# A change to a kernel

A Trainium2 kernel in Tile. Each change is traced through the code before it is run; then its result is given, and at the end why.

## The inputs

From the reference program:

~~~python
D_MODEL = 1024
BATCH = 1
SEQ = 512
DEPTH = 1
N_META = 16
HEAD_DIM = 64
SWA_Q_HEADS = D_MODEL // (2 * HEAD_DIM)
SWA_KV_HEADS = max(SWA_Q_HEADS // 4, 1)
SWA_GROUP = SWA_Q_HEADS // SWA_KV_HEADS
FOX_HEADS = D_MODEL // (2 * HEAD_DIM)
SWA_Q_W = SWA_Q_HEADS * HEAD_DIM
SWA_KV_W = SWA_KV_HEADS * HEAD_DIM
FOX_W = FOX_HEADS * HEAD_DIM
D_MIX = SWA_Q_W + FOX_W
OFF_QA = SWA_Q_W
OFF_KA = OFF_QA + SWA_KV_W
OFF_VA = OFF_KA + SWA_KV_W
OFF_QB = OFF_VA + FOX_W
OFF_KB = OFF_QB + FOX_W
OFF_VB = OFF_KB + FOX_W
D_PROJ = OFF_VB + FOX_HEADS
WINDOW = 128
BLOCK = 128
N_BUCKETS = 32
MAX_DISTANCE = 128
D_FF = -(-8 * D_MODEL // (3 * 256)) * 256
EPS = 1e-6
NEG_INF = -1e30
CHUNK = 64
A_HEADS = 8
A_DK = 128
A_DV = 128
A_QK = A_HEADS * A_DK
A_V = A_HEADS * A_DV
CONV_W = 4
CONV_CH = 2 * A_QK + A_V
B_HEADS = 8
B_DK = 128
B_DV = 128
B_K = B_HEADS * B_DK
B_V = B_HEADS * B_DV
IN_SPLITS = (A_QK, A_QK, A_V, A_HEADS, A_HEADS, A_V, B_K, B_V, B_K, B_V, D_MODEL, D_MODEL)
def setup_inputs(seed=0):
    out = dict(first_inputs(seed))
    for name, value in second_inputs(seed + 1).items():
        if name != "x":
            out[name + "_2"] = value
    return out
def setup_inputs(seed=0):
    import zlib
    import numpy as np
    out = dict(_drawn_inputs(seed))
    spreads = {}
    factors = {'sinks': 8.0,
     'norm1_2': 4.811,
     'a_onorm_2': 19.729,
     'b_lower_bound_2': 31.036,
     'b_onorm_2': 64.0,
     'norm2_2': 30.224,
     'final_norm_2': 8.08}
    for name, (base, spread) in spreads.items():
        noise = np.random.default_rng([zlib.crc32(name.encode()), seed]).standard_normal(out[name].shape)
        drawn = base * np.exp(spread * noise) if base else spread * noise
        out[name] = jnp.asarray(drawn.astype(out[name].dtype))
    for name, factor in factors.items():
        out[name] = (out[name] * factor).astype(out[name].dtype)
    return out
~~~

## The kernel

This version passes the check below. Parts that the changes do not touch are left out, as marked.

~~~python
from contextlib import ExitStack
import numpy as np
import concourse.bass as bass
import concourse.tile as tile
from concourse import mybir
from concourse._compat import with_exitstack
F32 = mybir.dt.float32
F32R = mybir.dt.float32r
BF16 = mybir.dt.bfloat16
I32 = mybir.dt.int32
U32 = mybir.dt.uint32
U8 = mybir.dt.uint8
AF = mybir.ActivationFunctionType
OP = mybir.AluOpType
AX = mybir.AxisListType
PSUM = bass.MemoryType.PSUM
P = 128
T = 512
NB = 4
D = 1024
KC = 8
NM = 16
TE = T + NM
# ... lines 24 to 49 left out
PROJ1 = [("qa", 0), ("qa", 1), ("qb", 0), ("kb", 0), ("qb", 1), ("kb", 1), ("qa", 2), ("qa", 3), ("qb", 2), ("kb", 2), ("qb", 3), ("kb", 3)]
# ... lines 51 to 138 left out
def act(n, table=None):
    return ("A", 190 + n * 0.833, table) if table else ("A", 190 + n * 0.833)
def vec(n):
    return ("D", 70 + n / 0.96)
def pool(n):
    return ("G", 120 + 2 * n)
pool_ = pool
def mm32(n, k=1):
    return ("P", k * 1.68 * max(n, 128))
def mm32h(m, k=1):
    return ("P", k * 1.68 * m)
def mmr(n, k=3):
    return ("P", k * 0.425 * n)
# ... lines 152 to 158 left out
class Stream:
    def __init__(self, b):
        self.b, self.items, self.raw, self.out = b, [], {}, {}
    def add(self, key, src, w, eng="D"):
        self.items.append((key, src, w, eng))
    def loads(self):
        b = self.b
        for key, src, w, _ in self.items:
            yield "acq", "raw"
            self.raw[key] = b.t(b.wp, [P, 1024], F32, tag="raw", bufs=RAW)[:, :w]
            b.nc.sync.dma_start(self.raw[key], src)
            yield "spawn", g_dma(P * w * 4, ("raw", key))
    def splits(self):
        b = self.b
        for key, src, w, eng in self.items:
# ... lines 174 to 178 left out
            b.nc.scalar.copy(hi, raw)
            yield vec(w) if eng == "D" else pool(w)
            (b.nc.vector if eng == "D" else b.nc.gpsimd).tensor_sub(lo, raw, hi.bitcast(F32))
# ... lines 182 to 186 left out
class Builder:
    def __init__(self, ctx, tc, ins, outs, dump=None):
# ... lines 189 to 194 left out
        self.ps = ctx.enter_context(tc.tile_pool(name="ps", bufs=8, space=PSUM, reuse_waits="tile"))
# ... lines 196 to 199 left out
        self.d.tokens(raw=RAW, w=WBUF, pj=2, m=6, hg=0)
# ... lines 201 to 211 left out
    def pool(self, stack, name, bufs=1, side=None):
        return stack.enter_context(self.tc.tile_pool(name=name, bufs=bufs, side=side, reuse_waits="tile"))
# ... lines 214 to 219 left out
    def bank(self):
        return self.t(self.ps, [P, 512], F32, tag="bk")
# ... lines 222 to 237 left out
    def weights(self, upto):
        i, add = self.i, self.W.add
        if upto in (1, 99):
            for ci in range(2):
                for k0, n in V1:
                    add(("v", ci, k0), i["w_in_v"][ci][:, 320 * k0:320 * (k0 + n)], 320 * n, "G" if ci == 0 else "D")
            add("f", i["w_in_f"], 64)
            add("ka", i["w_in_s"][4], D)
            for nm, j in PROJ1:
                add((nm, j), i["w_in_s"][j + {"qa": 0, "qb": 5, "kb": 9}[nm]], D)
# ... lines 248 to 276 left out
    def split(self, raw, hi, lo):
        self.nc.scalar.copy(hi, raw)
# ... lines 279 to 289 left out
    def g_mm(self, hT, w, ps):
        nc = self.nc
        for kc in range(0, KC, 2):
            yield mmr(sum(c for _, _, c in ps), 6)
            for k in (kc, kc + 1):
                a = [t_[:, k * P:(k + 1) * P] for t_ in w]
                for p, o, c in ps:
# ... lines 297 to 323 left out
    def rsqrt(self, out, ss, n, part=None):
        nc, np_ = self.nc, ss.shape[0]
        v = self.t(self.sm, [P, 2], F32, tag="rsq")[:np_]
        ev = self.uid("rsq")
        def g_half():
            yield vec(1)
            if part is None:
                nc.vector.tensor_scalar(v[:, 0:1], ss, -0.5 / n, -0.5 * EPS, OP.mult, OP.add)
            else:
                nc.vector.scalar_tensor_tensor(v[:, 0:1], ss, -0.5 / n, part[:, 1:2], OP.mult, OP.add)
# ... lines 334 to 336 left out
        nc.scalar.activation(out, ss, AF.Ln, scale=1.0 / n, bias=self.eps[:np_] if part is None else part[:, 0:1])
        yield act(1, "le")
        nc.scalar.activation(out, out, AF.Exp, scale=-0.5)
        yield "wait", ev
        yield vec(250)
        nc.vector.scalar_tensor_tensor(v[:, 1:2], out, v[:, 0:1], out, OP.mult, OP.mult)
        nc.vector.scalar_tensor_tensor(out, v[:, 1:2], 1.5, out, OP.add, OP.mult)
    def rs_part(self, part, ss, n):
        yield vec(100)
        self.nc.vector.tensor_scalar(part[:, 0:1], ss, 1.0 / n, EPS, OP.mult, OP.add)
        self.nc.vector.tensor_scalar(part[:, 1:2], ss, -0.5 / n, -0.5 * EPS, OP.mult, OP.add)
    def g_part(self, eng, fn, n, ev):
        yield {"A": act, "D": vec, "G": pool}[eng](n)
        fn({"A": self.nc.scalar, "D": self.nc.vector, "G": self.nc.gpsimd}[eng])
        yield "set", ev
    def g_norm(self, pool_, xb, grow, hT, c0, ev, bufs, np_=P, keep=None, eng="D", free=None, part=None):
# ... lines 353 to 363 left out
            yield "spawn", self.g_part("G", lambda e: e.tensor_mul(y[:, 512:], xb[:, 512:], g2), 512, (ev, "xg"))
# ... lines 365 to 370 left out
        if eng == "G":
            yield "wait", (ev, "xg")
            second = lambda e: e.activation(y[:, 512:], y[:, 512:], AF.Copy, scale=ss[:, 1:2])
        else:
            second = lambda e: e.scalar_tensor_tensor(y[:, 512:], xb[:, 512:], ss[:, 1:2], g2, OP.mult, OP.mult)
        yield "spawn", self.g_part("A" if eng == "G" else "D", second, 512, (ev, "y")), 1
        yield vec(512)
        nc.vector.scalar_tensor_tensor(y[:, :512], xb[:, :512], ss[:, 1:2], grow[:np_, :512], OP.mult, OP.mult)
        for half in range(2):
# ... lines 380 to 383 left out
            yield "acq", "pj"
# ... lines 385 to 390 left out
            nc.scalar.copy(h, p)
            yield vec(4 * np_)
            nc.vector.tensor_sub(l, p, h.bitcast(F32))
            yield "rel", "pj"
        yield "set", ev
    def row(self, pool, name, n=D):
        src = self.i[name]
        tl = pool.tile([P, n], F32, name="row_" + name, tag="row_" + name)
        self.nc.sync.dma_start(tl, bass.AP(tensor=src.tensor, offset=src.offset, ap=[[0, P], [1, n]]))
        return tl
    def g_out_proj(self, name, act, c0, n, outs, free=None):
        def mm(p, c, b, wt, u):
            self.mm3(p, act(c, b), [t_[:, u * 512:(u + 1) * 512] for t_ in wt], c == c0, c == c0 + n - 1)
        for half in range(2):
            ps, held = [None] * NB, []
            for c, k in chunk_pairs(c0, n):
                wt = yield from self.W.get((name, half, c))
                if half and c >= c0 + n - 2 * HELD:
                    held.append((c, k, wt))
                    continue
                for u in range(k):
                    yield "wait", (name, c + u)
                    for b in range(NB):
                        if ps[b] is None:
                            yield "acq", "m"
                            ps[b] = self.bank()
                        yield mmr(512)
                        mm(ps[b], c + u, b, wt, u)
                yield "rel", "w"
            for b in range(NB):
                for c, k, wt in held:
                    yield mmr(512, 3 * k)
                    for u in range(k):
                        mm(ps[b], c + u, b, wt, u)
                    if b == NB - 1:
                        yield "rel", "w"
                yield "spawn", outs[half](b, ps[b]), 2 + BP * b
        yield "set", (name, "done")
    def residual(self, pool, post, src, pre, hT, ev, part=None):
# ... lines 430 to 434 left out
        def half_in(b, p, half):
            c = slice(half * 512, (half + 1) * 512)
# ... lines 437 to 456 left out
        def half0(b, p):
            yield ("A", 0, "le")
# ... lines 459 to 462 left out
        def fetch(b):
            xo[b] = self.t(pool, [P, D], F32, tag="pres", bufs=2)
            yield "dma", 4 * P * D
            nc.sync.dma_start(xo[b], src(b))
            yield "set", (ev, "src", b)
        def done(b, p):
# ... lines 469 to 471 left out
            yield "wait", (ev, "src", b)
# ... lines 473 to 476 left out
            def add(e, c):
                e.scalar_tensor_tensor(o[:, c], y[:, b, c], ss[:, b, 4:5], o[:, c], OP.mult, OP.add)
                nc.sync.dma_start(self.xd[:, b, c], o[:, c])
            yield "spawn", self.g_part("D", lambda e: add(e, slice(512, D)), 512, ((ev, b), "o"))
            yield vec(512)
            add(nc.vector, slice(0, 512))
# ... lines 483 to 485 left out
            if b < 2:
                if b:
                    yield "wait", (ev, "src", 2)
                yield from fetch(b + 2)
        return half0, done
    def g_evac(self, eng, fn, n, tag, ev=None):
        yield act(n) if eng == "A" else vec(n)
        fn()
        if tag:
            yield "rel", tag
        if ev:
            yield "set", ev
    def log1pexp_neg_abs(self, pool_, z, np_, n, tag):
        nc = self.nc
        tl = lambda s: self.t(pool_, [np_, n], F32, tag=tag + s, bufs=1)
        e, u, c, l = tl("e"), tl("u"), tl("c"), tl("l")
        yield vec(n)
        nc.vector.scalar_tensor_tensor(e, z, -1.0, z, OP.mult, OP.max)
        yield act(n, "le")
        nc.scalar.activation(e, e, AF.Exp, scale=-1.0)
        yield vec(2 * n)
        nc.vector.tensor_scalar(u, e, 1.0, None, OP.add)
        nc.vector.scalar_tensor_tensor(c, u, -1.0, e, OP.add, OP.subtract)
# ... lines 509 to 515 left out
    def block1(self, s2):
# ... lines 517 to 520 left out
        with ExitStack() as s1:
# ... lines 522 to 534 left out
            def part(c, p):
                yield act(T)
                nc.scalar.copy(mh[0][:, c, :], p)
# ... lines 538 to 543 left out
            d.add(self.move("m", "pj", 2), 0)
# ... lines 545 to 552 left out
        with ExitStack() as s1:
# ... lines 554 to 557 left out
            keep = lambda half: lambda b, p: self.g_evac("A", lambda: nc.scalar.copy(part[:, b, half * 512:(half + 1) * 512], p), 512, "m")
# ... lines 559 to 568 left out
    def g_ffn(self, hT, ff):
        nc, i = self.nc, self.i
        at = {}
        def g_ff(j):
# ... lines 573 to 585 left out
            nc.scalar.copy(hi, sg)
# ... lines 587 to 604 left out
                yield "rel", "ff"
    def attention(self, mix, xin):
        nc, tc, i, d = self.nc, self.tc, self.i, self.d
        with ExitStack() as sa:
            d.tokens(xb=XB)
            pa = self.pool(sa, "b1a")
            tl = lambda shape, name, dt=F32: pa.tile(shape, dt, name=name, tag=name)
            fz = tl([8, TE], "fz")
            hT = self.normed(TE)
            with ExitStack() as sx:
                px = self.pool(sx, "b1x")
                rows = []
                def grow():
                    if not rows:
                        rows.append(self.row(px, "ln_pre_mix"))
                    return rows[0]
# ... lines 621 to 628 stand in the diff
                vm = tl([64, 3, 256], "vm")
                cmask = tl([P, P], "cmask", BF16)
                nc.gpsimd.memset(cmask, 0.0)
                nc.gpsimd.affine_select(out=cmask, in_=cmask, compare_op=OP.is_ge, fill=NEG, base=0, pattern=[[-1, P]], channel_multiplier=1)
                def fill():
                    yield "wait", ("n1", 3)
                    for t_, v_ in ((vm, 0.0), (qb[64:66], 1.0), (kb[64:66], 1.0)):
                        yield pool(1700)
                        nc.gpsimd.memset(t_, v_)
                    yield "set", "filled"
                d.add(fill(), 6)
                d.add(self.W.splits(), 6)
                d.add(self.W.loads(), 7)
                d.add(self.g_proj1(hT, fz, qa, ka, qb, kb, v, vm), 5)
                for b in range(NB + 1):
                    d.run(until=("n1", b))
            with ExitStack() as s:
                d.add(self.g_forget(self.pool(s, "b1f"), fz, qb, kb), 2)
                self.aw = pw = self.pool(s, "swa")
                sink = pw.tile([P, 2, 2, 2], F32, name="sink", tag="sink")
                src = i["sinks_p"]
                nc.sync.dma_start(sink.rearrange("p a b c -> p (a b c)"), bass.AP(tensor=src.tensor, offset=src.offset, ap=[[0, P], [1, 8]]))
                d.tokens(att=ATT, bias=5, ssc=4, fsc=3, two=1, pT=4)
                d.add(self.g_swa(sink.rearrange("p a b c -> p a (b c)"), qa, ka, v, vm, mix), 3)
                d.add(self.g_fox(cmask, qb, kb, v, vm, mix), 4)
# ... lines 654 to 657 left out
    def g_load_norm(self, pool_, src, grow, hT, c0, np_, ev, keep=None, put=None):
# ... lines 659 to 661 left out
        self.nc.sync.dma_start(xb, src)
# ... lines 663 to 667 left out
        yield from self.g_norm(pool_, xb, g, hT, c0, ev, 2, np_, keep, free="xb")
    def g_proj1(self, hT, fz, qa, ka, qb, kb, v, vm):
        nc, i, W = self.nc, self.i, self.W
        HS = ((0, NM + 2 * P), (NM + 2 * P, 2 * P))
        blk = lambda b: (P, NM + b * P) if b < NB else (NM, 0)
        def part(w, k0, n, b, ps, ci):
            np_, c0 = blk(b)
            yield "wait", ("n1", b)
            if ps[b] is None:
                yield "acq", "m"
                ps[b] = self.bank()
            yield mmr(320, 3 * n)
            for u in range(n):
                kc = k0 + u
                self.mm3(ps[b][:np_, :320], [t_[:, kc, c0:c0 + np_] for t_ in hT],
                         [t_[:, u * 320:(u + 1) * 320] for t_ in w], kc == 0, kc == KC - 1)
        for ci in range(2):
            ps, ws = [None] * (NB + 1), {}
            if ci == 0:
                for b in range(NB - 1):
                    for k0, n in V1:
                        if k0 not in ws:
                            ws[k0] = yield from W.get(("v", ci, k0))
                        yield from part(ws[k0], k0, n, b, ps, ci)
            for k0, n in V1:
                w = ws.get(k0) or (yield from W.get(("v", ci, k0)))
                for b in range(NB + 1) if ci else (NB - 1, NB):
                    yield from part(w, k0, n, b, ps, ci)
                yield "rel", "w"
            for b in range(NB + 1):
                np_ = P if b < NB else NM
                yield "spawn", self.g_evac("D", lambda b=b, ci=ci, np_=np_, p=ps[b]: nc.vector.tensor_copy(
# ... lines 700 to 704 left out
        for u, (o, c) in enumerate(HS):
            yield "acq", "pj"
            p = self.bank()[:8, :c]
            yield mmr(c, 24)
            for kc in range(KC):
                self.mm3(p, [t_[:, kc * 8:(kc + 1) * 8] for t_ in w], [h[:, kc, o:o + c] for h in hT], kc == 0, kc == KC - 1)
            yield "spawn", self.g_evac("A", lambda p=p, o=o, c=c: nc.scalar.activation(fz[:, o:o + c], p, AF.Identity, bias=bf), c, "pj",
                                       ("fz", u)), 2
        yield "rel", "w"
        def halves(k):
            w = yield from W.get(k)
            yield "acq", "pj"
            yield "acq", "pj"
            ps = [self.bank() for _ in HS]
            yield from self.g_mm(hT, w, [(p[:, :c], o, c) for p, (o, c) in zip(ps, HS)])
            yield "rel", "w"
            return ps
        for k in ["ka"] + [(nm, j) for nm, j in PROJ1]:
# ... lines 723 to 739 stand in the diff
                ps = yield from halves(k)
                for u, (o, c) in enumerate(HS):
                    def evk(p=ps[u], j=j, o=o, c=c):
                        for hf in range(2):
                            nc.vector.tensor_copy(kb[0:64, 2 * j + hf, o:o + c], p[64 * hf:64 * hf + 64, :c])
                    yield "spawn", self.g_evac("D", evk, 2 * c, "pj", ("kb", j, u)), 2
                continue
            w = yield from W.get(k)
            yield "acq", "pj"
            p = self.bank()
# ... lines 750 to 762 stand in the diff
        yield "wait", "filled"
        yield "dma", 10000
        for g in range(3):
            for hh in range(4):
                c = 64 * (hh % 2) if g == 0 else P + 256 * (g - 1) + 64 * hh
                self.nc.sync.dma_start(vm[NM * hh:NM * (hh + 1), g, 64 * hh:64 * hh + 64], v[:NM, NB, c:c + 64])
        yield "set", "vm"
    def g_forget(self, pg, fz, qb, kb):
        nc = self.nc
        for u in range(2):
            yield "wait", ("fz", u)
        l, (e, cum, ncum) = yield from self.log1pexp_neg_abs(pg, fz, 8, TE, "ls")
        yield vec(5 * TE)
        nc.vector.scalar_tensor_tensor(fz, fz, 0.0, l, OP.min, OP.subtract)
        nc.vector.tensor_tensor_scan(cum, self.one[:8, :].to_broadcast([8, TE]), fz, 0.0, OP.mult, OP.add)
        nc.vector.tensor_scalar(ncum, cum, -1.0, None, OP.mult)
# ... lines 779 to 781 left out
        nc.sync.dma_start(qb[64:65, :, :], cum[:, NM:])
        nc.sync.dma_start(kb[65:66, :, :], ncum)
        yield "set", ("cum",)
    def g_heads(self, ev, g, b, heads, v, vm, mix, sink=None):
# ... lines 786 to 789 left out
        pm = self.t(pw, [P, 4, NM], F32, tag="pm", bufs=ATT + 1)
        begun = []
        yield "fork", [f(st, pm, (po[:, 64 * hh:64 * hh + 64], begun)) for hh, f in enumerate(heads)]
# ... lines 793 to 798 left out
        nc.scalar.copy(mT, p)
        yield "rel", "m"
        yield vec(300)
        if sink is not None:
            nc.vector.tensor_add(st[:, 3], sink, st[:, 0])
            yield act(4, "le")
            nc.scalar.activation(st[:, 2], st[:, 3], AF.Exp)
            yield vec(100)
        if sink is not None or b == NB - 1:
            nc.vector.tensor_add(st[:, 1], st[:, 1], st[:, 2])
        nc.vector.reciprocal(st[:, 4], st[:, 1])
        yield "wait", "vm"
        yield mm32(256)
        nc.tensor.matmul(po, mT, vm, start=False, stop=True)
        yield vec(256)
        nc.vector.tensor_tensor(mix.rearrange("p (h c) -> p h c", c=64), po.rearrange("p (h c) -> p h c", c=64),
                                st[:, 4, :, None].to_broadcast([P, 4, 64]), OP.mult)
        yield "rel", "m"
        yield "rel", "att"
# ... lines 818 to 825 stand in the diff
            bt = []
            for hh in range(4):
                yield "wait", ("qa", 2 * g + hh // 2)
                yield "acq", "bias"
                t_ = self.t(self.aw, [P, 416], F32, tag="bias", bufs=5)
                bt.append(t_)
                yield "dma", P * 416 * 4
                nc.sync.dma_start(t_, i["swa_bias"][4 * (hh % 2) + 2 * g + hh // 2])
            for b in range(NB):
                yield "acq", "att"
                heads = [lambda st, pm, po, hh=hh, b=b, g=g: self.g_swa1(bt[hh], b, g, hh, qa, ka, v, sink, st, pm, po) for hh in range(4)]
                yield "spawn", self.g_heads("swa", g, b, heads, v, vm[:, 0], mix[:, b, 256 * g:256 * g + 256], sink[:, g])
            for hh in range(4):
                for b in range(NB):
                    yield "wait", ("swb", g, hh, b)
                yield "rel", "bias"
    def g_swa1(self, bt, b, g, hh, qa, ka, v, sink, st, pm, po):
        nc, pw = self.nc, self.aw
        k0 = 64 * (hh % 2)
        w = 2 * P if b else P
# ... lines 846 to 853 stand in the diff
        nc.vector.tensor_add(sc[:, :n], ps[:, :n], bt[:, :272] if b else bt[:, 272:416])
        nc.vector.reduce_max(st[:, 0, hh:hh + 1], sc[:, :n], axis=AX.X)
        nc.vector.tensor_scalar(st[:, 0, hh:hh + 1], st[:, 0, hh:hh + 1], sink[:, g, hh:hh + 1], -1.0, OP.max, OP.mult)
        yield "rel", "m"
        yield "set", ("swb", g, hh, b)
        yield act(n, "le")
        nc.scalar.activation(sc[:, :n], sc[:, :n], AF.Exp, bias=st[:, 0, hh:hh + 1], accum_out=st[:, 1, hh:hh + 1])
        yield from self.g_pv(sc, NM, w // P, "ssc", v, b + 1 - w // P, slice(k0, k0 + 64), pm[:, hh], po, "A")
    def g_pv(self, sc, c0, nb, tok, v, b0, vc, pm, po, eng):
        nc = self.nc
        yield pool(NM)
        nc.gpsimd.tensor_copy(pm, sc[:, :NM])
        yield "acq", "m"
        p = self.bank()
        yield mmt(nb)
        for j in range(nb):
# ... lines 870 to 873 left out
        if eng == "A":
            yield act(nb * P)
            nc.scalar.copy(pT, p[:, :nb * P])
# ... lines 877 to 885 left out
    def g_fox(self, cmask, qb, kb, v, vm, mix):
# ... lines 887 to 889 left out
        for g in range(2):
            for j in (2 * g, 2 * g + 1):
                yield "wait", ("qb", j)
                for u in range(2):
                    yield "wait", ("kb", j, u)
            for b in range(NB):
                yield "acq", "att"
                heads = [lambda st, pm, po, hh=hh, b=b, g=g: self.g_fox1(cmask, b, 4 * g + hh, hh, qb, kb, v, st, pm, po) for hh in range(4)]
                yield "spawn", self.g_heads("fox", g, b, heads, v, vm[:, 1 + g], mix[:, b, 512 + 256 * g:768 + 256 * g])
    def g_fox1(self, cmask, b, h, hh, qb, kb, v, st, pm, po):
        nc, pw = self.nc, self.aw
        n = NM + P * (b + 1)
        q = qb[:, h, b * P:(b + 1) * P]
# ... lines 903 to 908 left out
        parts = [(banks[0], 0, n - P), (banks[1], n - P, P)] if two else [(banks[0], 0, n)]
        yield mm32(n, 1 + two * 0.1)
        for u, (p, o, c) in enumerate(parts):
            own = u == len(parts) - 1
# ... lines 913 to 916 left out
        for u, (p, o, c) in enumerate(parts):
            nc.vector.reduce_max(st[:, u * 3, hh:hh + 1], p[:, :c], axis=AX.X, negate=True)
        if two:
            nc.vector.tensor_tensor(st[:, 0, hh:hh + 1], st[:, 0, hh:hh + 1], st[:, 3, hh:hh + 1], OP.min)
# ... lines 921 to 923 left out
        for u, (p, o, c) in enumerate(parts):
            nc.scalar.activation(sc[:, o:o + c], p[:, :c], AF.Exp, bias=st[:, 0, hh:hh + 1], accum_out=st[:, 1 + u, hh:hh + 1])
# ... lines 926 to 929 left out
        yield from self.g_pv(sc, NM, b + 1, "fsc", v, 0, slice(P + 64 * h, P + 64 * h + 64), pm[:, hh], po, "AD"[h % 2])
    def block2_setup(self, s):
        nc, i = self.nc, self.i
        k = self.b2 = self.pool(s, "b2")
        tl = lambda shape, name, dt=F32: k.tile(shape, dt, name=name, tag=name)
# ... lines 935 to 955 left out
        idb = self.ident[:64, None, :].to_broadcast([64, NB, P])
# ... lines 957 to 965 left out
    def g_gates(self, hT):
        nc, i, k = self.nc, self.i, self.b2
        tl = lambda shape, name, dt=F32: k.tile(shape, dt, name=name, tag=name)
# ... lines 969 to 983 left out
        nc.vector.tensor_scalar(self.lb1, self.lb, -1.0, 1.0, OP.mult, OP.add)
        nc.vector.tensor_scalar(al, al, -1.0, None, OP.mult)
# ... lines 986 to 990 left out
        nc.vector.tensor_add(z, p[:, :, 8:16], dtb[:, None, :].to_broadcast([P, NB, 8]))
# ... lines 992 to 998 left out
        nc.vector.tensor_mul(la, z, al[:, None, :].to_broadcast([P, NB, 8]))
# ... lines 1000 to 1004 left out
        yield mm32(P, 3)
# ... lines 1006 to 1019 left out
        yield mm32(P, 4)
# ... lines 1021 to 1027 left out
    def block2_begin(self):
        self.front, self.gate = {}, {}
        self.d.tokens(nr=1, hnr=1, gt=2, **{"f" + nm: self.bufs(nm) for nm in self.NAMES})
        self.d.add(self.g_proj2(self.hT), 8)
    NAMES = ("q", "k", "v", "ga", "f", "bq", "gb", "vT")
    def bufs(self, nm):
        return 1 if nm == "vT" else 3 if nm in FR3 else 2
    def g_proj2(self, hT):
# ... lines 1036 to 1039 left out
        yield from self.g_tiles(hT, keys[:3], "pj", "n3", out)
# ... lines 1041 to 1043 left out
        yield mmr(T, 24)
# ... lines 1045 to 1048 left out
        yield from self.g_tiles(hT, keys[3:], "pj", "n3", out, 0)
        keys = [("gate", j, u) for j in range(KC) for u in range(2)]
        names = iter(self.NAMES[:7] * 2 + ("vT", "sig"))
        for k in keys:
            nm = next(names)
            yield "acq", "gt" if nm == "sig" else "f" + nm
            w = yield from self.W.get(k)
            yield "acq", "pj"
# ... lines 1057 to 1059 left out
            yield "spawn", self.g_gate(k, nm, p), 2
        yield "set", "proj2"
    def g_ba(self, p):
# ... lines 1063 to 1065 left out
        nc.scalar.copy(s, p[:16, :])
# ... lines 1067 to 1072 left out
    def g_gate(self, k, nm, p):
        g = self.gate[k[1:]] = self.t(self.pf, [P, T], F32, tag="fr" + nm if nm != "sig" else nm, bufs=2 if nm == "sig" else self.bufs(nm))
        yield act(T, "sig")
        self.nc.scalar.activation(g, p, AF.Sigmoid)
        yield "rel", "pj"
        yield "set", k
    def g_front(self, h, j, p, tag):
        nc = self.nc
        nm = self.NAMES[j]
        yield "wait", "heads"
        yield "acq", "f" + nm
        fr = self.front.setdefault(h, {})
        c = fr[nm] = self.t(self.pf, [P, T], F32, tag="fr" + nm, bufs=self.bufs(nm))
        if j < 3:
            cw = self.cw[:, 8 * j + h, :]
            yield act(T)
            nc.scalar.activation(c, p, AF.Copy, scale=cw[:, 3:4])
            for s in range(1, 4):
                yield vec(T)
                nc.vector.scalar_tensor_tensor(c[:, s:], p[:, :T - s], cw[:, 3 - s:4 - s], c[:, s:], OP.mult, OP.add)
        else:
            yield act(T)
            nc.scalar.copy(c, p)
        yield "rel", tag
        yield "set", (h, nm) if nm == "vT" else (h, nm, "raw")
        if nm == "gb":
            for nm2 in self.NAMES[:7]:
                yield "wait", (h, nm2, "raw")
            for nm2 in ("k", "q", "f", "bq", "v", "ga", "gb"):
                c2 = fr[nm2]
                if nm2 in ("f", "gb"):
                    yield act(T, "sig")
                    nc.scalar.activation(c2, c2, AF.Sigmoid)
                    yield "set", (h, nm2)
                else:
# ... lines 1108 to 1110 left out
                    nc.scalar.activation(sg, c2, AF.Sigmoid)
                    yield "spawn", self.g_mul(c2, sg, (h, nm2)), 3
# ... lines 1113 to 1117 left out
    def g_finish(self, pool_, o, gain, gate, tag, done, ev, qs):
# ... lines 1119 to 1126 left out
        nc.scalar.copy(hi, sq)
# ... lines 1128 to 1131 left out
        yield mmr(T, 2)
# ... lines 1133 to 1135 left out
        nc.scalar.activation(sq, p, AF.Ln, bias=self.eps2, scale=1.0 / P)
        yield "rel", "m"
        yield act(T, "le")
        nc.scalar.activation(sq, sq, AF.Exp, scale=-0.5)
        yield vec(T)
        nc.vector.scalar_tensor_tensor(sq, o, gain, sq, OP.mult, OP.mult)
# ... lines 1142 to 1146 left out
        for t_ in done:
            yield "rel", t_
        yield "set", ev
    def g_finish_tok(self, pool_, o, gain, gate, done, ev):
# ... lines 1151 to 1156 left out
        nc.scalar.activation(st[:, 1], st[:, 0], AF.Ln, bias=self.eps, scale=1.0 / P)
        yield act(4, "le")
        nc.scalar.activation(st[:, 1], st[:, 1], AF.Exp, scale=-0.5)
        yield vec(T)
        nc.vector.tensor_tensor(on, o, st[:, 1, :, None].to_broadcast([P, NB, P]), OP.mult)
# ... lines 1162 to 1170 left out
        nc.vector.scalar_tensor_tensor(out, p, gain, gate, OP.mult, OP.mult)
        yield "rel", "hg"
        for t_ in done:
# ... lines 1174 to 1179 left out
    def take_second(self, t_, p, lv, m):
        s = 1 << lv
        sh = [m, NB, 64 // s, s]
        mk = self.second(self.lvT[:m, lv, :], s)[:, None].to_broadcast(sh)
# ... lines 1184 to 1193 left out
    def g_decay(self, pool_, h):
        nc, R = self.nc, self.gd[h]
        tl = lambda tag, shape=(P, T), dt=F32, **kw: self.t(pool_, list(shape), dt, tag=tag, **kw)
        blk = lambda t_, b: t_[:, b * P:(b + 1) * P]
        lg = [tl("lg" + u, dt=F32R) for u in "hl"]
        for t_, l in zip(lg, self.las):
            yield pool(2 * T)
            nc.gpsimd.tensor_mul(t_.rearrange("p (b c) -> p b c", b=NB), self.m_gt[:, None, :].to_broadcast([P, NB, P]),
                                 l.bitcast(F32)[:, :, h, None].to_broadcast([P, NB, P]))
        yield "acq", "m"
        p = self.bank()
        yield mmr(T, 1)
        nc.tensor.matmul(p, self.sel[:, h:h + 1].to_broadcast([64, P]), self.hl, start=True, stop=True)
# ... lines 1207 to 1210 left out
        if h:
            for nm in ("cn", "aq"):
                yield "wait", (h - 1, nm)
        yield "acq", "m"
        p = self.bank()
        yield mmr(T)
# ... lines 1217 to 1230 left out
        nc.scalar.copy(du, p)
        yield "rel", "m"
        yield "set", (h, "decay")
    def g_keys(self, pool_, h):
        nc, R = self.nc, self.gd[h]
        tl = lambda tag, shape=(P, T), dt=F32, **kw: self.t(pool_, list(shape), dt, tag=tag, **kw)
# ... lines 1237 to 1253 left out
        nc.scalar.activation(st[:, 2], st[:, 1], AF.Exp, scale=-0.5)
        yield vec(250)
        nc.vector.tensor_mul(st[:, 4], self.beta[:, :, h], st[:, 2])
        nc.vector.scalar_tensor_tensor(st[:, 5], st[:, 4], -1.0, st[:, 2], OP.mult, OP.mult)
        nc.vector.tensor_mul(st[:, 3], self.dbt[:, :, h], st[:, 5])
        yield "set", (h, "st")
        for b in range(NB):
            yield act(P)
            nc.scalar.activation(blk(kdc, b), blk(p, b), AF.Copy, scale=self.kd[:, b, h:h + 1])
        yield "rel", "m"
        yield "set", (h, "keys")
    def g_gdn1(self, pool_, h):
        nc = self.nc
        tl = lambda tag, shape=(P, T), dt=F32, **kw: self.t(pool_, list(shape), dt, tag=tag, **kw)
        blk = lambda t_, b: t_[:, b * P:(b + 1) * P]
        v4 = lambda t_: t_.rearrange("p (b c) -> p b c", b=NB)
        for nm in ("decay", "st", "q", "v"):
            yield "wait", (h, nm)
# ... lines 1272 to 1276 left out
        def g_cn():
            yield "acq", "m"
            p = self.bank()
            yield mm32(P, 4)
# ... lines 1281 to 1283 left out
            for b in range(NB):
                yield vec(P)
                nc.vector.scalar_tensor_tensor(blk(cn, b), blk(p, b), R["st"][:, 5, b:b + 1], blk(R["dl"], b), OP.mult, OP.mult)
# ... lines 1287 to 1289 left out
        def g_qk():
            yield "acq", "m"
            p = self.bank()
            yield mm32(P, 4)
# ... lines 1294 to 1303 left out
            nc.scalar.activation(q, q, AF.Square, scale=float(P * EPS ** 0.5))
        def g_tok():
# ... lines 1306 to 1312 left out
            for b in range(NB):
                yield act(P)
                nc.scalar.activation(blk(vb, b), blk(p, b), AF.Copy, scale=R["st"][:, 4, b:b + 1])
            yield "rel", "m"
        def g_inverse():
# ... lines 1318 to 1320 left out
            nc.gpsimd.tensor_copy(v4(invT), self.ident[:, None, :].to_broadcast([P, NB, P]))
# ... lines 1322 to 1329 left out
            nc.vector.copy_predicated(v4(invT), self.lvT[:, 0, None, :].to_broadcast([P, NB, P]), v4(p))
            yield "rel", "m"
            for lv in range(1, 7):
# ... lines 1333 to 1348 left out
                nc.scalar.copy(v4(inv)[:m, :, :w], v4(pi)[:m, :, :w])
# ... lines 1350 to 1361 left out
                nc.scalar.copy(xt[:m], px[:m, :256])
# ... lines 1363 to 1385 left out
        for b in range(NB):
# ... lines 1387 to 1389 left out
            if S is not None:
                yield mm32(P)
# ... lines 1392 to 1396 left out
                nc.vector.scalar_tensor_tensor(r2, p[:, :P], R["st"][:, 3, b:b + 1], r, OP.mult, OP.add)
                r = r2
                yield mm32(P)
                nc.tensor.matmul(blk(po, b), S, blk(R["db"], b), start=True, stop=False)
            yield mm32(P)
# ... lines 1402 to 1404 left out
            nc.scalar.copy(vn, p[:, P:2 * P])
            if b < NB - 1:
                pS = p[:, 256:384]
                yield mm32(P)
                nc.tensor.matmul(pS, blk(R["kdc"], b), vn, start=True, stop=True)
            yield mm32(P)
            nc.tensor.matmul(blk(po, b), vn, blk(R["aq"], b), start=S is None, stop=True)
            if b < NB - 1:
# ... lines 1413 to 1416 left out
                else:
                    nc.vector.scalar_tensor_tensor(S2, S, self.gl[:, b, h:h + 1], pS, OP.mult, OP.add)
# ... lines 1419 to 1423 left out
    def g_hgrn(self, pool_):
        yield "wait", "gates"
        for h in range(8):
            for nm in ("f", "bq", "vT"):
                yield "wait", (h, nm)
            yield from self.g_hgrn1(pool_, h)
    def g_hgrn1(self, pool_, h):
        nc = self.nc
        tl = lambda tag, shape=(P, T), dt=F32, **kw: self.t(pool_, list(shape), dt, tag=tag, **kw)
# ... lines 1433 to 1437 left out
        pv = self.bank()
        yield mmt(4)
        for b in range(NB):
            nc.tensor.transpose(blk(pv, b), blk(fr["vT"], b), self.ident)
# ... lines 1442 to 1444 left out
        nc.scalar.copy(vtok, pv)
        yield "rel", "hg"
        yield vec(T)
        nc.vector.tensor_scalar(f, f, self.lb1[:, h:h + 1], self.lb[:, h:h + 1], OP.mult, OP.add)
        k, q = tl("k"), tl("q")
        yield vec(T)
        nc.vector.tensor_scalar(k, f, -1.0, 1.0, OP.mult, OP.add)
# ... lines 1452 to 1457 left out
        def g_take(pa, lv, m):
            if lv < 0:
                yield vec(T)
                nc.vector.copy_predicated(v4(aT), self.lvT[:, 7, None, :].to_broadcast([P, NB, P]), v4(pa))
# ... lines 1462 to 1466 left out
        for lv in range(-1, 7):
# ... lines 1468 to 1471 left out
            yield mm32h(m, 4) if lv >= 0 else mm32(P, 4)
# ... lines 1473 to 1478 left out
            if lv < 0:
                yield "rel", "fbq"
                continue
# ... lines 1482 to 1486 left out
            nc.vector.tensor_mul(qv[:, :, 1, :], qv[:, :, 1, :], Fv[:, :, 0:1].to_broadcast(sh))
            nc.vector.tensor_mul(kv[:, :, 0, :], kv[:, :, 0, :], Fv[:, :, 1:2].to_broadcast(sh))
# ... lines 1489 to 1500 left out
        nc.scalar.copy(kt, p[:, :3 * P])
# ... lines 1502 to 1504 left out
        yield mm32(P, 3)
# ... lines 1506 to 1510 left out
        for b in range(1, NB - 1):
            nc.vector.scalar_tensor_tensor(blk(S, b), blk(S, b - 1), F[:, b:b + 1], blk(p, b), OP.mult, OP.add)
# ... lines 1513 to 1517 left out
        yield mm32(P, 2 * NB - 1)
# ... lines 1519 to 1525 left out
    def block2(self):
        nc, tc, i, d = self.nc, self.tc, self.i, self.d
        with ExitStack() as s1:
# ... lines 1529 to 1541 left out
            def g_split():
                for n, (o, (_, u, h)) in enumerate(self.outs):
# ... lines 1544 to 1547 left out
                    nc.scalar.copy(hi, o)
# ... lines 1549 to 1565 left out
    def wo2_outs(self):
        nc, r = self.nc, {}
        def half0(b, p):
            yield ("A", 0, "le")
# ... lines 1570 to 1599 left out
    def g_branch(self, oh, ol, m2):
        for j in range(KC):
            for u in range(2):
# ... lines 1603 to 1605 left out
                for kc in range(KC):
                    yield "wait", ("os", u, kc)
                    yield mmr(T)
# ... lines 1609 to 1611 left out
    def g_mix(self, j, u, p, m2):
# ... lines 1613 to 1625 left out
        nc.scalar.copy(m2[0][:, j, :], g)
# ... lines 1627 to 1700 left out
    def g_peer_pe(self, hT):
# ... lines 1702 to 1705 left out
        yield from self.g_tiles(hT, [("pq", j) for j in range(3)], "pj", "n4", out)
        self.acc, n, held = None, 0, []
        for k in order[3:]:
# ... lines 1709 to 1712 left out
            if k[0] == "pq":
                yield "acq", "pj"
# ... lines 1715 to 1717 left out
                yield "spawn", out(k, p, "pj"), 2
            elif k[0] == "u":
                if U0 <= k[1] < LEAD:
                    yield "wait", ("batch", min(int((k[1] - U0) * UB), (NB - 1) * (P // 4) - 1))
                yield "acq", "pj"
# ... lines 1723 to 1726 left out
            else:
# ... lines 1728 to 1737 left out
                if P - 3 <= j < P - 1:
                    continue
                for b in range(NB - 1):
                    c = slice(b * P, (b + 1) * P)
                    for half in range(2):
                        for j, w, wh, wl in held:
                            yield mmr(512, 3)
                            for a_, v_, first, last in ((wh, w[0], True, False), (wh, w[1], False, False), (wl, w[0], False, True)):
                                nc.tensor.matmul(self.acc[b][half], a_[:, c], v_[:, half * 512:(half + 1) * 512],
# ... lines 1747 to 1754 left out
    def g_gelu(self, j, p):
# ... lines 1756 to 1760 left out
        yield "rel", "pj"
        yield "set", ("u", j)
    def g_scores(self, n, p, tag):
# ... lines 1764 to 1768 left out
        nc.scalar.copy(qt, p)
# ... lines 1770 to 1772 left out
        yield mm32(P, 4)
# ... lines 1774 to 1779 left out
        nc.scalar.copy(sc.rearrange("p b c -> p (b c)"), p)
# ... lines 1781 to 1804 left out
    def g_route(self, h, bs, ei):
        nc = self.nc
        tl = lambda tag, shape, dt=F32, bufs=2: self.t(self.rt, list(shape), dt, tag=tag, bufs=bufs)
# ... lines 1808 to 1815 left out
        nc.vector.tensor_scalar(tf[:, 0], tf[:, 0], float(P), None, OP.mult)
        cs, ci = tl("cs", [P, NB, 50]), tl("ci", [P, NB, 50])
        for c, parts in ((cs, PAIRS), (ci, PAIRS8)):
            t_ = ts if c is cs else tf
            yield vec(70 * len(parts) + 200)
            o = 0
            for a, na, b, n in parts:
                sh = [P, NB, na, n]
                nc.vector.tensor_add(c[:, :, o:o + na * n].rearrange("p b (a u) -> p b a u", u=n),
                                     t_[:, 1, :, None, b:b + n].to_broadcast(sh), t_[:, 0, :, a:a + na, None].to_broadcast(sh))
# ... lines 1826 to 1834 left out
        for n, (b, nb, r, np_) in enumerate(((0, 4, 0, 20), (0, 2, 8, 50), (2, 2, 8, 50))):
# ... lines 1836 to 1840 left out
            nc.vector.tensor_tensor(oh, self.pair[:, None, None, :np_].to_broadcast(sh), pf[:, b:b + nb, r:r + 8, None].to_broadcast(sh), OP.is_equal)
            yield "spawn", self.g_times(oh, ci[:, b:b + nb, None, :np_].to_broadcast(sh), (h, n))
# ... lines 1843 to 1851 left out
        oh, dst, ev, n = o
# ... lines 1853 to 1855 left out
    def g_peer_gates(self, pool_, bs, ei, ex, idx):
# ... lines 1857 to 1862 left out
        nc.vector.tensor_tensor(bs, bs, den[:, :, :, None].to_broadcast(sh), OP.subtract)
# ... lines 1864 to 1874 left out
        nc.vector.tensor_mul(bs, bs, den[:, :, :, None].to_broadcast(sh))
        yield "set", "gate"
    def g_dense_gates(self, pool_, gate, idx, gd):
        nc = self.nc
        tl = lambda tag, shape, dt=F32, bufs=2: self.t(pool_, list(shape), dt, tag=tag, bufs=bufs)
# ... lines 1880 to 1883 left out
        for b in range(1, NB):
# ... lines 1885 to 1898 left out
            for g in range(P // TB):
# ... lines 1900 to 1902 left out
                c = slice(g * TB, (g + 1) * TB)
                hi, lo = tl("hi", [P, TB, 16]), tl("lo", [P, TB, 8])
                yield vec(2 * 16 * TB + 8 * TB + 140)
                for t_, r in ((hi, 3), (lo, 4)):
                    sh = list(t_.shape)
                    nc.vector.tensor_tensor(t_, io[:, None, :sh[2]].to_broadcast(sh), tr[:, r, c, None].to_broadcast(sh), OP.is_equal)
                nc.vector.tensor_mul(hi, hi, tr[:, 2, c, None].to_broadcast([P, TB, 16]))
# ... lines 1910 to 1919 left out
    def g_three(self, oa, hi, lo, t0, ev, end):
        c, sh = slice(t0 + 1, t0 + 4), [P, 3, 16, 8]
        yield pool(3 * P)
        self.nc.gpsimd.tensor_mul(oa[:, 1:, :].rearrange("p t (a c) -> p t a c", c=8),
                                  hi[:, c, :, None].to_broadcast(sh), lo[:, c, None, :].to_broadcast(sh))
# ... lines 1925 to 1927 left out
    def g_hot(self, oa, ob, io, c, tr, gs, t0, ev, dst, last):
        nc = self.nc
        yield vec(180 + 60 + 4 * P)
        nc.vector.tensor_scalar(oa[:, 0, :], io, tr[:, 0, c:c + 1], tr[:, 2, c:c + 1], OP.is_equal, OP.mult)
# ... lines 1932 to 2045 left out
            yield "spawn", self.g_part("G", lambda e, xb=xb, half=half: e.tensor_mul(xb, xb, g[:, half * 512:(half + 1) * 512]), 512, ("out", b, half))
# ... lines 2047 to 2059 left out
    def fake(self, grow, ev, hT, keep=None):
# ... lines 2061 to 2112 left out
def layout(a):
# ... lines 2114 to 2116 left out
    qa = w[:, :512].reshape(D, 8, 64)[:, heads].reshape(D, 512)
# ... lines 2118 to 2180 left out
~~~

## The check

Each version is built for the chip and then run in the instruction-level simulator with its race detector on. The run must end, and the outputs must be finite and agree with the reference within bounds. A version can fail by a data race, a semaphore race, a deadlock, NaN or inf, wrong values, a read of memory that it has not written, or a refusal by the build. The simulator fills memory that was never written with NaN and refuses most reads of bytes that still belong to an earlier tile. Tile gives a tile its slot at its first write; tiles of one tag take their slots in the order in which the code first writes them, while other ready work may be reordered; a deadlock over slots is found when the kernel is built. The race detector takes semaphore waits and drains, with what follows from them, as order. Queue order serves between TensorE's matmuls and transposes, except in the row-tile case below; on another engine it does not order a compute instruction's write after an earlier compute instruction's read, whatever the distance. It also counts as data races, when nothing orders them, two engines on one PSUM bank and 32-partition quadrant, reads included; two matmuls from different row tiles of one tiling mode into one bank and quadrant; and two Pool instructions in which different Q7 cores both read or both write the same 16 partitions, the cores being counted from each operand's start partition. A wait on an engine's compute instruction covers its earlier compute instructions. Most reads of SBUF or PSUM bytes last written under another tensor's name are refused, padding included.

## Change 1, to the kernel above

~~~diff
--- before.py
+++ after.py
@@ -621,8 +621,8 @@
                 for b in range(NB + 1):
                     d.add(self.g_load_norm(px, xin[:, b, :] if b < NB else i["meta_tokens"], grow, hT, NM + b * P if b < NB else 0,
                                            P if b < NB else NM, ("n1", b)), 1)
-                qa = tl([P, 4, T], "qa")
-                ka = tl([P, NB, 2 * P + NM], "ka")
+                qa = tl([P, 8, T], "qa", F32R)
+                ka = (tl([P, 2, NB, 2 * P + NM], "kah", F32R), tl([64, 2, NB, 2 * P + NM], "kal", F32R))
                 qb = tl([66, 8, T], "qb")
                 kb = tl([66, 8, TE], "kb")
                 v = tl([P, NB + 1, 640], "v")
@@ -723,17 +723,35 @@
             if k == "ka":
                 ps = yield from halves(k)
                 c2 = lambda p, o: p[:, o:o + 2 * P].rearrange("p (b c) -> p b c", c=P)
-                def evka(u, p=ps):
+                def evka(e, u, v, p=ps):
+                    kh, kl = ka[0][0:64, v], ka[1][:, v]
+                    pv = [t_[64 * v:64 * v + 64] for t_ in p]
                     if u == 0:
-                        nc.vector.tensor_copy(ka[:, :, :NM], p[0][:, None, :NM].to_broadcast([P, NB, NM]))
-                        nc.scalar.copy(ka[:, 0, NM:NM + P], p[0][:, NM:NM + P])
-                        nc.vector.tensor_copy(ka[:, 1:3, NM:NM + P], c2(p[0], NM))
-                        nc.scalar.copy(ka[:, 1, NM + P:], p[0][:, NM + P:NM + 2 * P])
+                        parts = [((slice(None), slice(0, NM)), pv[0][:, None, :NM].to_broadcast([64, NB, NM])),
+                                 ((0, slice(NM, NM + P)), pv[0][:, NM:NM + P]),
+                                 ((slice(1, 3), slice(NM, NM + P)), c2(pv[0], NM)),
+                                 ((1, slice(NM + P, NM + 2 * P)), pv[0][:, NM + P:NM + 2 * P])]
                     else:
-                        nc.vector.tensor_copy(ka[:, 3, NM:NM + P], p[1][:, :P])
-                        nc.scalar.copy(ka[:, 2:4, NM + P:], c2(p[1], 0))
-                for u in range(2):
-                    yield "spawn", self.g_evac("A", lambda u=u: evka(u), 500, "pj", ("ka", u)), 2
+                        parts = [((3, slice(NM, NM + P)), pv[1][:, :P]),
+                                 ((slice(2, 4), slice(NM + P, NM + 2 * P)), c2(pv[1], 0))]
+                    for (b, c), src in parts:
+                        if e == "A":
+                            nc.scalar.copy(kh[:, b, c], src)
+                        else:
+                            nc.vector.tensor_sub(kl[:, b, c], src, kh[:, b, c].bitcast(F32))
+                def g_ka():
+                    for u in range(2):
+                        for v_ in range(2):
+                            yield act(900 - 400 * u)
+                            evka("A", u, v_)
+                            yield vec(900 - 400 * u)
+                            evka("D", u, v_)
+                        yield "rel", "pj"
+                    for v_ in range(2):
+                        yield pool(1088)
+                        nc.gpsimd.tensor_copy(ka[0][64:128, v_], ka[0][0:64, v_].bitcast(F32))
+                    yield "set", "ka"
+                yield "spawn", g_ka(), 2
                 continue
             nm, j = k
             if nm == "kb":
@@ -750,13 +768,22 @@
             yield from self.g_mm(hT, w, [(p, NM, T)])
             yield "rel", "w"
             if nm == "qa":
-                ev = lambda p=p, j=j: nc.scalar.activation(qa[:, j, :], p, AF.Copy, scale=0.125)
-            else:
-                def ev(p=p, j=j):
-                    for hf in range(2):
-                        nc.scalar.activation(qb[0:64, 2 * j + hf, :], p[64 * hf:64 * hf + 64, :], AF.Copy, scale=0.125)
-            yield "spawn", self.g_evac("A", ev, T if nm == "qa" else 2 * T, "pj", k), 2
+                yield "spawn", self.g_qa(qa, j, p), 2
+                continue
+            def ev(p=p, j=j):
+                for hf in range(2):
+                    nc.scalar.activation(qb[0:64, 2 * j + hf, :], p[64 * hf:64 * hf + 64, :], AF.Copy, scale=0.125)
+            yield "spawn", self.g_evac("A", ev, 2 * T, "pj", k), 2
         yield from self.move("pj", "m", 2)
+    def g_qa(self, qa, j, p):
+        for hf in range(2):
+            q, src = qa[:, 2 * j + hf, :], p[64 * hf:64 * hf + 64, :]
+            yield act(T)
+            self.nc.scalar.activation(q[0:64], src, AF.Copy, scale=0.125)
+            yield vec(T)
+            self.nc.vector.scalar_tensor_tensor(q[64:128], src, 0.125, q[0:64].bitcast(F32), OP.mult, OP.subtract)
+        yield "rel", "pj"
+        yield "set", ("qa", j)
     def g_vm(self, v, vm):
         for b in range(2):
             yield "wait", ("v", b, NB)
@@ -818,8 +845,7 @@
         yield "set", (ev, g, b)
     def g_swa(self, sink, qa, ka, v, vm, mix):
         nc, i = self.nc, self.i
-        for u in range(2):
-            yield "wait", ("ka", u)
+        yield "wait", "ka"
         for b in range(NB + 1):
             yield "wait", ("v", 0, b)
         for g in range(2):
@@ -846,8 +872,10 @@
         n = w + NM
         yield "acq", "m"
         ps = self.bank()
-        yield mm32(n)
-        nc.tensor.matmul(ps[:, :n], qa[k0:k0 + 64, 2 * g + hh // 2, b * P:(b + 1) * P], ka[k0:k0 + 64, b, :n], start=True, stop=True)
+        yield mmr(n, 2)
+        q = qa[:, 4 * g + hh, b * P:(b + 1) * P]
+        nc.tensor.matmul(ps[:, :n], q, ka[0][:, hh % 2, b, :n], start=True, stop=False)
+        nc.tensor.matmul(ps[:, :n], q[0:64], ka[1][:, hh % 2, b, :n], start=False, stop=True)
         yield "acq", "ssc"
         sc = self.t(pw, [P, 272], F32, tag="sc", bufs=4)
         yield vec(2 * n + 200)
~~~

### Trace

1. The diff, hunk by hunk.
 - Tiles: `qa` goes from [128,4,512] F32 to [128,8,512] F32R. `ka` becomes a pair: `kah` [128,2,4,272] and `kal` [64,2,4,272], both F32R, in pool `b1a`.
 - `k == "ka"`: `evka` now takes an engine, `u` and `v`. `g_ka` writes high parts on ScalarE and low parts on VectorE, releases `pj` twice, copies `kah` partitions 0-63 to 64-127 on Pool, and sets "ka".
 - `qa` evacuation moves into `g_qa`: ScalarE writes the high part, VectorE the low part at 64:128. The `qb` path keeps its code.
 - `g_swa` waits for "ka" in place of ("ka", 0) and ("ka", 1).
 - `g_swa1`: one fp32 matmul becomes two F32R matmuls into the same bank.

2. Space. `qa` grows from 8192 to 16384 bytes per partition. Old `ka` was 4·272·4 = 4352 bytes; the new pair is 8704 + 8704 = 17408. Total growth is 21248 bytes. The other pools' sizes are largely in omitted lines, so no total can be formed and no refusal follows from the print.

3. Head indices. The old read was `qa[k0:k0+64, 2*g + hh//2]`. `g_qa` writes head `2*j + hf` for the half at 64·hf. With j = 2g + hh//2 and hf = hh%2, this is 4g + 2(hh//2) + hh%2 = 4g + hh. For g=0, hh=0 it is 0; for g=0, hh=3 it is 3; for g=1, hh=3 it is 7. The read `qa[:, 4 * g + hh, ...]` agrees, and `hh % 2` picks the KV head that `k0` picked.

4. Arithmetic. Partitions 0-63 of a head hold qh and 64-127 hold ql = 0.125·src − qh. The first matmul gives qh·kh + ql·kh if `kah` holds kh in both halves; the second adds qh·kl. Only ql·kl is dropped, a product of two rounding remainders. The flags are `start=True, stop=False`, then `start=False, stop=True`, over the same columns :n, so the second accumulates on bits that the first set. Values hold.

5. Do the two matmuls break a row-tile rule? The first contracts 128 partitions, the second 64 from partition 0. The check names different row tiles of one tiling mode; a full-height matmul and a 64-row one are not two tiles of one mode. The Trainium skill's TensorE page says that matmuls start and complete in program order. The pair stays ordered.

6. Operands of `g_qa`. The VectorE instruction reads `src` in PSUM at 0 or 64, `q[0:64]` in SBUF at 0, and writes SBUF at 64. It has one PSUM tensor input and one SBUF tensor input, so neither the limit of one PSUM tensor nor the rule on two SBUF inputs in different quadrants applies. `tensor_sub(kl..., src, kh...)` has the same form with output at 0. ScalarE and VectorE touch the same bank in turn; the subtraction depends on the ScalarE result, so that pair has a data dependency as well as Tile's bank tracking.

7. Tokens and events. `halves` acquires `pj` twice. `g_ka` yields `"rel", "pj"` once per u, thus twice. `g_qa` releases the single `pj` that its caller acquired, then sets ("qa", j), the event on which `g_swa` waits. "ka" is set after both copies. The printed consumers of ("ka", u) are the removed loop alone. No starvation appears.

8. Which bytes of `kah[0:64, v]` are written? The lists run as follows, with NM = 16, P = 128.
 - u=0: all four b, columns 0:16.
 - u=0: b=0, columns 16:144.
 - u=0: b=1 and 2, columns 16:144.
 - u=0: b=1, columns 144:272.
 - u=1: b=3, columns 16:144.
 - u=1: b=2 and 3, columns 144:272.
 So b=1, 2 and 3 are full over 0:272, while b=0 is covered over 0:144. Columns 144:272 of b=0 have no writer, for v=0 and v=1 alike. In the old code that gap was harmless, since `w = 2 * P if b else P` gives n = 144 at b=0.

9. Does anything now read the gap? `nc.gpsimd.tensor_copy(ka[0][64:128, v_], ka[0][0:64, v_].bitcast(F32))` names every b and every column: 4·272 = 1088 elements per partition, as `yield pool(1088)` also says. At v_=0 the source includes `kah[0:64, 0, 0, 144:272]`, 128 elements (512 bytes) on each of 64 partitions; at v_=1 the same of plane 1. Could a memset cover them? `fill` memsets `vm`, `qb[64:66]` and `kb[64:66]`; `cmask` has its own memset. The tile is created just before, under the name "kah", and its printed writers are those of step 8 plus this copy, whose destination is partitions 64-127. The low-part writes go to `kal`. The gap has no earlier write under this name, so the copy reads memory never written or left by an earlier tile.

10. Could the gap reach a result? The scores at b=0 read `:n` = 144 columns of both halves, so the copied garbage is never multiplied. Outputs would be finite; the fault is the read itself, on every schedule.

11. Pool cores. The copy's source starts at 0 and its destination at 64; core 0 reads 0-15 and writes 64-79 within `kah`. Both copies use the same mapping, and they touch different v planes. No clash between cores arises there.

12. Weighing. Indices, flags, tokens and engine operands hold. The one certain fault is the whole-plane Pool copy, met in the first block's projection before sliding-window attention starts. The forecast is a refused read of unwritten bytes at the v_=0 copy.

Verdict before the run: it reads memory that it has not written, or goes out of bounds (chance of passing: 4 in 100).

### Result

The version read memory that it had not written, or went out of bounds.

~~~text
RuntimeError: Attempt to read data for sbuf tensor kah_101 (id: 15) accessed memory that's partially uninitialized
~~~

## Trying a fix

Step 9 found this fault. The tile `kah_101` in the message is `kah`; its partially uninitialized part is columns 144:272 of block 0, read by the 1088-element Pool copy. The repair tried here copies only written columns: 144 for block 0 and 272 for blocks 1 to 3.

~~~diff
--- before.py
+++ after.py
@@ -749,6 +749,7 @@
                         yield "rel", "pj"
                     for v_ in range(2):
-                        yield pool(1088)
-                        nc.gpsimd.tensor_copy(ka[0][64:128, v_], ka[0][0:64, v_].bitcast(F32))
+                        yield pool(960)
+                        for b, c in ((0, NM + P), (slice(1, NB), NM + 2 * P)):
+                            nc.gpsimd.tensor_copy(ka[0][64:128, v_, b, :c], ka[0][0:64, v_, b, :c].bitcast(F32))
                     yield "set", "ka"
                 yield "spawn", g_ka(), 2
~~~

The two copies read 144 + 3·272 = 960 elements per partition, all written by ScalarE, and supply every high-part column that the score matmuls read. Pool core mapping, tiles, tokens and events stay as they were. The risk is a fault hidden behind the early refusal, in the mixed 128-row and 64-row matmuls, in the accuracy of the F32R split, or in the left-out score lines. A pass is likely. Chance of passing: 86 in 100.

The patched version passed the check.

The pass confirms that the unwritten columns were the fault, and that the matmul pair and the F32R split hold in the simulator; the patched version was not run on a chip. The patch cures the read and gives up no overlap and no part of the change. The forecast names a risk in "the left-out score lines", but `g_swa1` is printed in full between the kernel and the diff. No other printed copy needs mending.

## Why change 1 failed

The deciding rule comes from the check: most reads of unwritten bytes are refused, a copy's included, whether or not the result is used. The old kernel left the same gap in `ka`, but `w = 2 * P if b else P` kept the reads of b=0 short of it, and no printed line copied the whole tile.

On a chip the stray 128 would be copied to columns that the matmuls at b=0, reading `:n`, never touch, so by the code only the checker objects (not run).

The trace in hindsight. The forecast was right. Step 9 decided it, setting the full-plane copy against the coverage list of step 8; step 10 rightly found that the gap could not reach a result.

Step 2 could form no space total because other pools are left out; the patched version, with the same tiles, settles that they fit. Its pass also settles, for the simulator, what steps 4 to 7 and 11 found: values, the 128-row and 64-row matmul pair, engine operands, tokens and Pool cores. The message names the tensor but neither the instruction nor the plane, so the v_=0 copy of step 12 remains likely.

To carry over. When a change adds a wider read of a buffer that was filled piecewise, such as a whole-tile or whole-plane copy, list the written ranges per block and compare them with what the new instruction reads. A gap that earlier readers skipped by a shorter length is refused by the checker once a copy like this one reads it.
